# A change to a kernel

A Trainium2 kernel in raw Bass. Each change is traced through the code before it is run; then its result is given, and at the end why.

## The inputs

From the reference program:

~~~python
D_MODEL = 1024
BATCH = 1
SEQ = 256
DEPTH = 1
N_MEM = 256
SSD_EXPAND = 2
D_INNER = SSD_EXPAND * D_MODEL
SSD_HEAD_DIM = 64
SSD_HEADS = D_INNER // SSD_HEAD_DIM
SSD_GROUPS = 4
SSD_STATE = 128
CONV_WIDTH = 4
SSD_CHUNK = 128
XBC_DIM = D_INNER + 2 * SSD_GROUPS * SSD_STATE
MLA_HEADS = 16
QK_NOPE_DIM = 64
QK_ROPE_DIM = 32
QK_HEAD_DIM = QK_NOPE_DIM + QK_ROPE_DIM
V_HEAD_DIM = 64
Q_LORA_RANK = 384
KV_LORA_RANK = 256
ROPE_THETA = 10000.0
Q_BLOCK = 128
XA_HEADS = 4
XA_HEAD_DIM = D_MODEL // XA_HEADS
N_EXPERT_GROUPS = 4
EXPERTS_PER_GROUP = 8
N_EXPERTS = N_EXPERT_GROUPS * EXPERTS_PER_GROUP
TOP_K = 2
D_EXPERT = 256
RMS_EPS = 1e-6
IN_SPLITS = (D_INNER, XBC_DIM, SSD_HEADS, Q_LORA_RANK, KV_LORA_RANK, QK_ROPE_DIM, D_MODEL, D_MODEL)
IN_PROJ_DIM = D_INNER + XBC_DIM + SSD_HEADS + Q_LORA_RANK + KV_LORA_RANK + QK_ROPE_DIM + 2 * D_MODEL
PLE_DIM = 256
MIX_WIDTH = D_MODEL
HG_WIDTH = D_MODEL // 2
HG_HEADS = 4
HG_DK = HG_WIDTH // HG_HEADS
HG_CHUNK = 64
def setup_inputs(seed=0):
    out = dict(first_inputs(seed))
    for name, value in second_inputs(seed + 1).items():
        if name != "x":
            out[name + "_2"] = value
    return out
def setup_inputs(seed=0):
    import zlib
    import numpy as np
    out = dict(_drawn_inputs(seed))
    spreads = {}
    factors = {'ssd_norm': 3.183,
     'q_a_norm': 8.0,
     'kv_a_norm': 4.364,
     'norm_xattn': 5.792,
     'norm_mem': 3.575,
     'b_router_group': 22.523,
     'b_router_expert': 25.839,
     'hg_out_norm_2': 2.814,
     'norm_moe': 6.75,
     'sb_out_norm_2': 2.807}
    for name, (base, spread) in spreads.items():
        noise = np.random.default_rng([zlib.crc32(name.encode()), seed]).standard_normal(out[name].shape)
        drawn = base * np.exp(spread * noise) if base else spread * noise
        out[name] = jnp.asarray(drawn.astype(out[name].dtype))
    for name, factor in factors.items():
        out[name] = (out[name] * factor).astype(out[name].dtype)
    return out
~~~

## The kernel

This version passes the check below. Parts that the changes do not touch are left out, as marked.

~~~python
import numpy as np
import concourse.bass as bass
from concourse import mybir
F32 = mybir.dt.float32
F32R = mybir.dt.float32r
I32 = mybir.dt.int32
U8 = mybir.dt.uint8
ALU = mybir.AluOpType
ACT = mybir.ActivationFunctionType
AX = mybir.AxisListType
KB = 1024
NEG = -1.0e30
EPS = 1e-6
NRAW = 4
NSPL = 3
PIECE = 2048
def flat(x):
    if x is None:
        return []
    if isinstance(x, list):
        return [t for y in x for t in flat(y)]
    return [x]
class Prog:
    ENGINES = ("pe", "act", "dve", "pool", "sp")
    def __init__(self):
        self.q = {e: [] for e in self.ENGINES}
        self.held = {e: [] for e in self.ENGINES}
        self.count = {}
    def put(self, e, fn, after, chain=True):
        waits = flat(after) + self.held[e]
        self.held[e] = []
        if chain and e in ("act", "dve", "pool") and self.q[e]:
            waits.append((e, len(self.q[e]) - 1))
        self.q[e].append((fn, waits, None))
        return e, len(self.q[e]) - 1
    def dma(self, out, in_, sem, after=None, eng="sp"):
        waits = flat(after) + self.held[eng]
        self.held[eng] = []
        self.count[sem] = self.count.get(sem, 0) + 16
        self.q[eng].append((lambda e: e.dma_start(out, in_), waits, sem))
        return "dma", sem, self.count[sem]
    def last(self):
        return [(e, len(self.q[e]) - 1) for e in ("pe", "act", "dve", "pool") if self.q[e]]
    def barrier(self):
        for e in ("pe", "act", "dve", "pool"):
            self.held[e] += [t for t in self.last() if t[0] != e]
    def act(self, out, in_, func, after=None, chain=True, **kw):
        return self.put("act", lambda e: e.activation(out, in_, func, **kw), after, chain)
    def tt(self, out, a, b, op, after=None, chain=True):
        return self.put("dve", lambda e: e.tensor_tensor(out, a, b, op), after, chain)
    def ts(self, out, a, s1, s2, op0, op1=None, after=None):
        if op1 is None:
            return self.put("dve", lambda e: e.tensor_scalar(out, a, s1, None, op0), after)
        return self.put("dve", lambda e: e.tensor_scalar(out, a, s1, s2, op0, op1), after)
    def stt(self, out, a, s, b, op0, op1, after=None):
        return self.put("dve", lambda e: e.scalar_tensor_tensor(out=out, in0=a, scalar=s, in1=b, op0=op0, op1=op1), after)
    def red(self, out, a, op, after=None):
        return self.put("dve", lambda e: e.tensor_reduce(out, a, AX.X, op), after)
    def copy(self, out, a, after=None):
        return self.put("dve", lambda e: e.tensor_copy(out, a), after)
    def mm(self, out, lhsT, rhs, start=True, stop=True, after=None, loose=False):
        return self.put("pe", lambda e: e.matmul(out, lhsT, rhs, start=start, stop=stop, skip_group_check=loose), after)
    def tr(self, out, in_, ident, after=None):
        return self.put("pe", lambda e: e.transpose(out, in_, ident), after)
    def emit(self, nc, sems):
        need = {e: set() for e in self.ENGINES}
        plans = {}
        for e in self.ENGINES:
            seen, plan = {}, []
            for fn, waits, sem in self.q[e]:
                best = {}
                for t in waits:
                    key, n = (t[0], t[1]) if t[0] != "dma" else (("dma", t[1]), t[2])
                    if key == e and e in ("pe", "sp"):
                        continue
                    if n == "all":
                        n = self.count[t[1]]
                    best[key] = max(best.get(key, -1), n)
                todo = []
                for key, n in best.items():
                    if seen.get(key, -1) < n:
                        seen[key] = n
                        todo.append((key, n))
                        if isinstance(key, str):
                            need[key].add(n)
                plan.append((fn, todo, sem))
            plans[e] = plan
        value = {}
        for e in self.ENGINES:
            n, value[e] = 0, {}
            for i in sorted(need[e]):
                n += 1
                value[e][i] = n
        def run(e, eng):
            for i, (fn, todo, sem) in enumerate(plans[e]):
                for key, n in todo:
                    if isinstance(key, str):
                        eng.wait_ge(sems[key], value[key][n])
                    else:
                        eng.wait_ge(sems[key[1]], n)
                ins = fn(eng)
                if sem is not None:
                    ins.then_inc(sems[sem], 16)
                elif i in need[e]:
                    ins.then_inc(sems[e], 1)
        return run
class Weights:
    def __init__(self, P, raw, hi, lo, seq):
        self.P, self.raw, self.hi, self.lo, self.seq = P, raw, hi, lo, seq
        self.rec = []
        self.nload = self.nsplit = self.i = 0
        self.split_tok, self.load_tok, self.free_tok = {}, {}, {}
    def _load(self, j):
        views, n = self.seq[j][:2]
        s = j % NRAW
        tok = None
        for off, a, b, v in views:
            dst = self.raw[s][:, off:off + a * b].rearrange("p (a b) -> p a b", a=a) if len(views) == 1 else None
            if dst is None:
                tot = sum(x[2] for x in views)
                dst = self.raw[s][:, 0:a * tot].rearrange("p (a b) -> p a b", a=a)[:, :, off:off + b]
            tok = self.P.dma(dst, v, f"w{s}", after=self.split_tok.get(j - NRAW))
        self.load_tok[j] = tok
    def _split(self, j):
        n, maps = self.seq[j][1:]
        s, d = j % NRAW, j % NSPL
        raw, hi, lo = self.raw[s], self.hi[d], self.lo[d]
        for dst, src in maps or [(lambda x: x[:, 0:n], lambda x: x[:, 0:n])]:
            t = self.P.act(dst(hi), src(raw), ACT.Copy, after=[self.load_tok[j], self.free_tok.get(j - NSPL)], chain=False)
            self.split_tok[j] = self.P.tt(dst(lo), src(raw), dst(hi).bitcast(F32), ALU.subtract,
                                          after=[t, self.load_tok[j], self.free_tok.get(j - NSPL)], chain=False)
    def ahead(self):
        while self.nsplit < len(self.seq) and self.nsplit <= self.i + 2 and \
                (self.nsplit < NSPL or self.nsplit - NSPL in self.free_tok):
            while self.nload < len(self.seq) and self.nload <= self.nsplit:
                self._load(self.nload)
                self.nload += 1
            self._split(self.nsplit)
            self.nsplit += 1
        while self.nload < len(self.seq) and self.nload - NRAW < self.nsplit:
            self._load(self.nload)
            self.nload += 1
    def next(self, views, maps=None, out=None):
        kt, cols = views[0][1], sum(v[2] for v in views)
        n = kt * cols
        assert n <= PIECE
        self.rec.append((views, n, maps))
        if self.seq is None:
            i = self.i
            self.i += 1
            self.free_tok[i] = None
            d = 0
            tok = None
        else:
            i = self.i
            self.ahead()
            self.i += 1
            d = i % NSPL
            tok = self.split_tok[i]
        n = out or n
        assert n <= PIECE
        h = self.hi[d][:, 0:n].rearrange("p (a b) -> p a b", a=kt)
        l = self.lo[d][:, 0:n].rearrange("p (a b) -> p a b", a=kt)
        return h, l, tok, i
    def free(self, i, tok):
        self.free_tok[i] = tok
class Banks:
    def __init__(self, P, banks):
        self.P, self.banks, self.i = P, banks, 0
        self.tok = [None] * len(banks)
    def get(self, among=None):
        among = among or range(len(self.banks))
        among = list(among)
        b = among[self.i % len(among)]
        self.i += 1
        t, self.tok[b] = self.tok[b], None
        return b, self.banks[b], t
    def free(self, b, tok):
        self.tok[b] = flat(tok)
NCONST = 8
def constants():
    p = np.arange(128)
    ident = np.eye(128, dtype=np.float32)
# ... lines 184 to 186 left out
    tri = (p[:, None] >= p[None, :]).astype(np.float32)
# ... lines 188 to 197 left out
    cst = np.concatenate([ident, qk, sl, st, tri, perm, extra], axis=1)
    masks = np.zeros((128, 7, 128), np.float32)
    for i in range(7):
        L = 2 << i
        same = (p[:, None] // L) == (p[None, :] // L)
        masks[:, i, :] = same & ((p[:, None] % L) < L // 2) & ((p[None, :] % L) >= L // 2)
    reset = np.tile((np.arange(1024) % 64 != 0).astype(np.float32)[None, :], (128, 1))
    return {"c_mat": cst, "c_masks": masks.reshape(128, 7 * 128), "c_reset": reset}
def program(nc, I, out, P, mem, seq, taps=None):
    sb = mem["sb"]
    W = Weights(P, mem["raw"], mem["hi"], mem["lo"], seq)
    B = Banks(P, mem["ps"])
    def tap(name, ap, after):
        if taps is not None:
            t = P.dma(taps[name], ap, "taps", after=after)
            for e in ("pe", "act", "dve"):
                P.held[e].append(t)
    def kp(v, kt):
        return v.rearrange("(k p) n -> p k n", p=128)
    XUh, XUl, H, T8, T8b = mem["XUh"], mem["XUl"], mem["H"], mem["T8"], mem["T8b"]
    cst, ones = mem["cst"], mem["ones"]
    ident = cst[:, 0:128]
    n_qk, n_sl, n_st, tri, perm = (cst[:, 128 * i:128 * (i + 1)] for i in range(1, 6))
    invf, iota = cst[:, 768:769], cst[:, 776:808]
    masks = mem["masks"]
    vec = mem["vec"]
    small = mem["small"]
    R = mem["R"]
# ... lines 226 to 270 left out
    for j in range(2):
        t_dsk = P.copy(dsk[64 * j:64 * j + 64, :],
                       d32[64 * j:64 * j + 64, :].rearrange("p (i two) -> p two i", two=2)[:, j, :], after=[t_c])
    def split(h, l, src, after):
        t = P.act(h, src, ACT.Copy, after=after)
        return P.tt(l, src, h.bitcast(F32), ALU.subtract, after=[t] + flat(after))
    def rstd(src, nt, D, after):
        sq = T8[:, 0:nt, :]
        t = P.act(sq, src[:, 0:nt, :], ACT.Square, after=after)
        b, ps, tf = B.get()
        for k in range(nt):
            tm = P.mm(ps[:, 0:256], ones[:, :], sq[:, k, :], k == 0, k == nt - 1, after=[t, tf, t_ones])
        r = mem["rs"]
        t = P.act(r[:, 0, :], ps[:, 0:256], ACT.Ln, after=[tm, t_eps], scale=1.0 / D, bias=epsc)
        B.free(b, t)
        t = P.act(r[:, 1, :], r[:, 0, :], ACT.Exp, scale=-0.5)
        return r[:, 1, :], t
    def norm(src, nt, D, gain, dst, after):
        r, t = rstd(src, nt, D, after)
        for k in range(nt):
            t2 = P.stt(dst[:, k, :], src[:, k, :], gain[:, k:k + 1], r, ALU.mult, ALU.mult, after=[t, after])
        return t2
    def norm_split(src, nt, D, gain, h, l, after):
        t = norm(src, nt, D, gain, T8b, after)
        return split(h, l, T8b[:, 0:nt, :], [t])
    def triple(ps, h, l, xh, xl, kt, first, last, after, k0=0, loose=False, hl=None):
        for k in range(kt):
            st, sp = first and k == 0, last and k == kt - 1
            P.mm(ps, h(k), xh(k), st, False, after=after, loose=loose)
            P.mm(ps, h(k), xl(k), False, False, loose=loose)
            t = P.mm(ps, l(k), xh(k), False, sp, loose=loose)
        return t
    def linear(w, c0, ncol, xh, xl, kt, ready, evac, k_cols=256):
        for c in range(c0, c0 + ncol, k_cols):
            h, l, tw, i = W.next([(0, kt, k_cols, kp(w, kt)[:, :, c:c + k_cols])])
            b, ps, tf = B.get()
            nt = k_cols // 128
            for j in range(nt):
                t = triple(ps[:, 256 * j:256 * j + 256], lambda k: h[:, k, 128 * j:128 * j + 128],
                           lambda k: l[:, k, 128 * j:128 * j + 128], lambda k: xh[:, k, :], lambda k: xl[:, k, :],
                           kt, True, True, [tw, tf, ready])
            W.free(i, t)
            B.free(b, evac((c - c0) // 128, nt, ps[:, 0:256 * nt].rearrange("p (t n) -> p t n", t=nt), t))
    def linear_tok(w, c0, ncol, xh, xl, kt, ready, evac):
        for c in range(c0, c0 + ncol, 256):
            h, l, tw, i = W.next([(0, kt, 256, kp(w, kt)[:, :, c:c + 256])])
            b, ps, tf = B.get()
            for j in range(2):
                t = triple(ps[:, 256 * j:256 * j + 256], lambda k: xh[:, k, 128 * j:128 * j + 128],
                           lambda k: xl[:, k, 128 * j:128 * j + 128], lambda k: h[:, k, :], lambda k: l[:, k, :],
                           kt, True, True, [tw, tf, ready])
            W.free(i, t)
            B.free(b, evac(c - c0, ps[:, :].rearrange("p (t n) -> p t n", t=2), t))
    def transposes(dst, srcs, after):
        toks = []
        for g in range(0, len(srcs), 4):
            b, ps, tf = B.get()
            n = min(4, len(srcs) - g)
            for j in range(n):
                t = P.tr(ps[:, 128 * j:128 * j + 128], srcs[g + j], ident, after=[after, tf, t_c])
            t = P.copy(dst(g, n), ps[:, 0:128 * n].rearrange("p (a n) -> p a n", a=n), after=[t])
            B.free(b, t)
            toks.append(t)
        return toks[-1]
    b, ps, tf = B.get()
# ... lines 336 to 339 left out
    toks = []
    for d0 in range(0, 8, 2):
        b, ps, tf = B.get()
# ... lines 343 to 347 left out
    t_h = t
# ... lines 349 to 354 left out
    TWO = 2.0 * np.pi
# ... lines 356 to 359 left out
    MAGIC = 12582912.0
# ... lines 361 to 379 left out
    h, l, tw, i = W.next([(0, 8, 32, kp(w_in, 8)[:, :, 5120:5152])], rep4, 1024)
    b, ps, tf = B.get()
# ... lines 382 to 396 left out
    b, ps, tf = B.get()
# ... lines 398 to 406 left out
    def ev_lora(f, n, ps, t, base):
        for j in range(n):
            d, k = dest[base + j]
            t = P.copy(d[:, k, :], ps[:, j, :], after=[t])
        return t
    linear(w_in, 5152, 512, xh, xl, 8, t_u, lambda f, n, ps, t: ev_lora(f, n, ps, t, f))
    b, ps, tf = B.get()
    for j, (c, n, m) in enumerate(((5664, 128, None), (5792, 32, rep4))):
        h, l, tw, i = W.next([(0, 8, n, kp(w_in, 8)[:, :, c:c + n])], m, 1024)
# ... lines 416 to 423 left out
    BT, CT = R("BT", [128, 4, 256], F32, 0), R("CT", [128, 4, 256], F32, 4 * KB)
# ... lines 425 to 430 left out
    acc_tok = [None] * 4
    def ev_conv(ch, n, ps, t, put):
        toks = []
        for j in range(n):
# ... lines 435 to 457 left out
    b, ps, tf = B.get()
# ... lines 459 to 472 left out
    M = R("M", [128, 2, 8, 128], F32, 64 * KB)
    CE = R("CE", [128, 8, 128], F32, 72 * KB)
# ... lines 475 to 497 left out
        b, ps, tf = B.get()
# ... lines 499 to 510 left out
        b, ps, tf = B.get()
# ... lines 512 to 529 left out
    def ev_z(f, n, ps, t):
        s = (f // 2) % 2
        t = P.act(sz[:, 2 * s:2 * s + n, :], ps, ACT.Silu, after=[t, zt[s]])
        zt[s] = P.tt(xs[:, f:f + n, :], xs[:, f:f + n, :], sz[:, 2 * s:2 * s + n, :], ALU.mult, after=[t])
        return t
    zt = [t_y, t_y]
    linear(w_in, 0, 2048, xh, xl, 8, t_u, ev_z)
    t_z = zt[1]
# ... lines 538 to 542 left out
    G = R("G", [128, 8, 256], F32, 0)
    t_g = [None]
    def ev_gate(f, n, ps, t):
        t_g[0] = P.act(G[:, f:f + n, :], ps, ACT.Sigmoid, after=[t])
        return t_g[0]
    linear(w_in, 5824, 1024, xh, xl, 8, t_u, ev_gate)
    def ev_ssd(f, n, ps, t):
        t_g[0] = P.tt(G[:, f:f + n, :], G[:, f:f + n, :], ps, ALU.mult, after=[t, t_g0])
        return t_g[0]
# ... lines 552 to 571 left out
        h, l, tw, i = W.next([(0, 3, 384, kp(wq, 3)[:, :, 384 * q:384 * q + 384])], qmap)
        h, l = (x.rearrange("p a b -> p (a b)") for x in (h, l))
        b, ps, tf = B.get()
# ... lines 575 to 577 left out
        t2 = P.act(qn[:, 2 * q:2 * q + 2, :], ps[:, :].rearrange("p (a n) -> p a n", a=2), ACT.Copy, after=[t])
        B.free(b, t2)
        b, ps, tf = B.get()
# ... lines 581 to 588 left out
        h, l, tw, i = W.next([(0, 2, 1024, kp(wkv, 2)[:, :, 1024 * q:1024 * q + 1024])], kvmap)
# ... lines 590 to 610 left out
        b, ps, tf = B.get()
# ... lines 612 to 627 left out
    SC = 96.0 ** -0.5
# ... lines 629 to 643 left out
        ta = P.stt(Pm0[:, :, :], p0[:, :].rearrange("p (a n) -> p a n", a=4), SC, nqk4, ALU.mult, ALU.add, after=[t0, t_ptr])
# ... lines 645 to 672 left out
        b, ps, tf = B.get()
# ... lines 674 to 684 left out
    def ev_gate2(f, n, ps, t):
        t_g[0] = P.act(G2[:, f:f + n, :], ps, ACT.Sigmoid, after=[t])
        return t_g[0]
# ... lines 688 to 690 left out
    def ev_mla(f, n, ps, t):
        t = P.tt(G2[:, f:f + n, :], G2[:, f:f + n, :], ps, ALU.mult, after=[t, t_g0])
        P.tt(G[:, f:f + n, :], G[:, f:f + n, :], G2[:, f:f + n, :], ALU.add, after=[t_gs])
        t_g[0] = t_mx[0] = split(MXh[:, f:f + n, :], MXl[:, f:f + n, :], G[:, f:f + n, :], P.last())
        return t
    t_mx = [None]
    linear(I["w_mla_out"][0], 0, 1024, OAh, OAl, 8, t_oa, ev_mla)
    def ev_res(f, n, ps, t):
        t_g[0] = P.tt(H[:, f:f + n, :], H[:, f:f + n, :], ps, ALU.add, after=[t])
        return t_g[0]
    linear(I["w_o"][0], 0, 1024, MXh, MXl, 8, t_mx[0], ev_res)
    t_h = t_g[0]
# ... lines 703 to 707 left out
        b, ps, tf = B.get()
# ... lines 709 to 719 left out
    def ev_to(dst):
        def ev(f, n, ps, t):
            t_g[0] = P.act(dst[:, f:f + n, :], ps, ACT.Copy, after=[t])
            return t_g[0]
        return ev
    def ev_tok(dst):
        def ev(c, ps, t):
            t_g[0] = P.act(dst[:, :, c:c + 256], ps, ACT.Copy, after=[t])
            return t_g[0]
        return ev
# ... lines 730 to 734 left out
    PXT = [R(f"PXT{j}", [128, 4, 256], F32, (24 + 4 * j) * KB) for j in range(2)]
    OXh, OXl = R("OXh", [128, 8, 256], F32R, 0), R("OXl", [128, 8, 256], F32R, 8 * KB)
    toks = []
# ... lines 738 to 762 left out
        b, ps, tf = B.get()
# ... lines 764 to 770 left out
    t_h = t_g[0]
    tap("h2", H[:, :, :], t_h)
    P.barrier()
    t_xt = norm_split(H, 8, 1024, col["norm_moe"], XUh[:, :, :], XUl[:, :, :], [t_h])
    CBt = R("CBt", [128, 32, 256], F32, 0)
    lg = R("lg", [128, 2, 40], F32, 32 * KB)
    rt = R("rt", [128, 256], F32, 33 * KB)
    comb = R("comb", [128, 2, 128], F32, 34 * KB)
    combT = R("combT", [128, 256], F32, 35 * KB)
    h, l, tw, i = W.next([(0, 8, 4, kp(I["w_router_group"][0], 8)), (4, 8, 32, kp(I["w_router_expert"][0], 8))])
    b, ps, tf = B.get()
# ... lines 782 to 789 left out
    def first_of(dst, v, mx, n, s):
        P.ts(dst, v, mx, None, ALU.is_equal)
        P.ts(s, dst, -1000.0, 1000.0, ALU.mult, ALU.add)
        P.tt(s, s, iota[:, 0:n], ALU.add)
        P.red(rt[:, 255:256], s, ALU.min)
        return P.ts(dst, iota[:, 0:n], rt[:, 255:256], None, ALU.is_equal)
    tzc = P.put("dve", lambda e: e.memset(comb[:, :, :], 0.0), None)
    for j in range(2):
        gl, el = lg[:, j, 0:4], lg[:, j, 4:36]
        gm, ng, gs, gw = (rt[:, i:i + 1] for i in range(0, 4))
        og, s4, e4 = rt[:, 8:12], rt[:, 12:16], rt[:, 16:20]
        ein, o1, o2, s8, ea = rt[:, 24:32], rt[:, 32:40], rt[:, 40:48], rt[:, 48:56], rt[:, 56:64]
        m1, m2, dl, w2, w1, dn = (rt[:, i:i + 1] for i in range(64, 70))
        big = rt[:, 96:128].rearrange("p (g e) -> p g e", g=4)
        P.red(gm, gl, ALU.max)
# ... lines 805 to 817 left out
        first_of(o2, ea, m2, 8, s8)
        t = P.tt(dl, m2, m1, ALU.subtract)
        t = P.act(w2, dl, ACT.Exp, after=[t])
        P.ts(dn, w2, 1.0, None, ALU.add, after=[t])
        P.put("dve", lambda e, w1=w1, dn=dn: e.reciprocal(w1, dn), None)
        P.tt(w1, w1, gw, ALU.mult)
        P.tt(w2, w2, w1, ALU.mult)
        P.ts(o1, o1, w1, None, ALU.mult)
        P.stt(o1, o2, w2, o1, ALU.mult, ALU.add)
        t = P.tt(comb[:, j, 0:32].rearrange("p (g e) -> p g e", g=4), o1.unsqueeze(1).broadcast_to([128, 4, 8]),
                 og.unsqueeze(2).broadcast_to([128, 4, 8]), ALU.mult)
    b, ps, tf = B.get()
    for j in range(2):
        t2 = P.tr(ps[:, 128 * j:128 * j + 128], comb[:, j, :], ident, after=[t, tf])
    t = P.copy(combT[:, :], ps[:, 0:256], after=[t2])
    B.free(b, t)
    tap("combT", combT[0:32, :], t)
    for q in range(16):
        b, ps, tf = B.get()
        for j in range(2):
            e = 2 * q + j
            t2 = P.mm(ps[:, 256 * j:256 * j + 256], ident[0:32, e:e + 1].broadcast_to([32, 128]), combT[0:32, :], after=[t, tf])
        t_cb = P.act(CBt[:, 2 * q:2 * q + 2, :], ps[:, :].rearrange("p (a n) -> p a n", a=2), ACT.Copy, after=[t2])
        B.free(b, t_cb)
    def gated(pfx, steps, xh, xl, ready):
        hs = [R(f"{pfx}hs{j}", [128, 2, 256], F32, (40 + 2 * j) * KB) for j in range(2)]
        ah = [R(f"{pfx}ah{j}", [128, 2, 256], F32R, (44 + 2 * j) * KB) for j in range(2)]
        al = [R(f"{pfx}al{j}", [128, 2, 256], F32R, (48 + 2 * j) * KB) for j in range(2)]
        ybanks = [B.banks[4 + j] for j in range(4)]
        yfree = flat([B.tok[4 + j] for j in range(4)])
        n = len(steps)
        used = [None, None]
        def up(e):
            g, u, _, scale, ts = steps[e]
            res = []
            for w in (g, u):
                h, l, tw, i = W.next([(0, 8, 256, kp(w, 8))])
                b, ps, tf = B.get(range(4))
                for j in range(2):
                    t = triple(ps[:, 256 * j:256 * j + 256], lambda k: h[:, k, 128 * j:128 * j + 128],
                               lambda k: l[:, k, 128 * j:128 * j + 128], lambda k: xh[:, k, :], lambda k: xl[:, k, :],
                               8, True, True, [tw, tf, ready])
                W.free(i, t)
                res.append((b, ps[:, :].rearrange("p (a n) -> p a n", a=2), t))
            s = e % 2
            (bg, pg, tg), (bu, pu, tu) = res
            t = P.act(hs[s][:, :, :], pg, ACT.Silu, after=[tg, used[s]])
            B.free(bg, t)
            t = P.tt(hs[s][:, :, :], hs[s][:, :, :], pu, ALU.mult, after=[t, tu])
            B.free(bu, t)
            if scale is not None:
                t = P.tt(hs[s][:, :, :], hs[s][:, :, :], scale.unsqueeze(1).broadcast_to([128, 2, 256]), ALU.mult, after=[ts])
            return split(ah[s][:, :, :], al[s][:, :, :], hs[s][:, :, :], [t, used[s]])
        def down(e, ta):
            h, l, tw, i = W.next([(0, 2, 1024, kp(steps[e][2], 2))])
            s = e % 2
            for d in range(8):
                ps = ybanks[d // 2][:, 256 * (d % 2):256 * (d % 2) + 256]
                for k in range(2):
                    st, sp = e == 0 and k == 0 and d % 2 == 0, e == n - 1 and k == 1
                    c = slice(128 * d, 128 * d + 128)
                    P.mm(ps, h[:, k, c], ah[s][:, k, :], st, False, after=[tw, ta, yfree], loose=True)
                    P.mm(ps, h[:, k, c], al[s][:, k, :], False, False, loose=True)
                    t = P.mm(ps, l[:, k, c], ah[s][:, k, :], False, sp, loose=True)
            W.free(i, t)
            used[s] = t
            return t
        ta = up(0)
        for e in range(n):
            tb = up(e + 1) if e + 1 < n else None
            t = down(e, ta)
            ta = tb
        return [y[:, :].rearrange("p (a n) -> p a n", a=2) for y in ybanks], t
    wg, wu, wd = I["w_exp_gate"][0], I["w_exp_up"][0], I["w_exp_down"][0]
    ys, t = gated("moe", [(wg[e], wu[e], wd[e], CBt[:, e, :], t_cb) for e in range(32)], XUh, XUl, t_xt)
    for j in range(4):
        t_h = P.tt(H[:, 2 * j:2 * j + 2, :], H[:, 2 * j:2 * j + 2, :], ys[j], ALU.add, after=[t])
        B.free(4 + j, t_h)
    t_h = norm(H, 8, 1024, col["norm_final"], H, [t_h])
    tap("h3", H[:, :, :], t_h)
    P.barrier()
    reset = R("reset", [128, 1024], F32, 70 * KB)
    t_reset = P.dma(reset[:, :], I["c_reset"], "reset", after=P.last())
    t_u2 = norm_split(H, 8, 1024, col["attn_pre_norm_2"], XUh[:, :, :], XUl[:, :, :], [t_h])
    w2 = I["w_in_2"][0]
    hq, hz = R("hq", [128, 4, 256], F32, 0), R("hz", [128, 4, 256], F32, 4 * KB)
# ... lines 904 to 906 left out
    def ev_f(dst, func):
        def ev(f, n, ps, t):
            t_g[0] = P.act(dst[:, f:f + n, :], ps, func, after=[t])
            return t_g[0]
        return ev
# ... lines 912 to 939 left out
    P.stt(a(e2), a(hz), 0.0, a(e1), ALU.min, ALU.subtract, after=[t])
# ... lines 941 to 948 left out
    P.tt(a(e3), a(e3), a(e2), ALU.add, after=[t])
# ... lines 950 to 958 left out
        b, ps, tf = B.get()
# ... lines 960 to 964 left out
    for lv in range(8):
        L = 2 << lv
        m = L // 2
        X = Xs[lv % 2]
# ... lines 969 to 1014 left out
        b, ps, tf = B.get()
# ... lines 1016 to 1028 left out
    Z = R("Z", [128, 4, 384], F32, 36 * KB)
# ... lines 1030 to 1055 left out
        b, ps, tf = B.get()
# ... lines 1057 to 1068 left out
    def post(src, gain, after):
        t = norm(src, 8, 1024, gain, T8b, after)
        return P.tt(H[:, :, :], H[:, :, :], T8b[:, :, :], ALU.add)
    t_h = post(mx, col["attn_post_norm_2"], [t_g[0]])
# ... lines 1073 to 1079 left out
    ys, t = gated("ffn", [(wgu[:, 256 * c:256 * c + 256], wgu[:, 2816 + 256 * c:2816 + 256 * c + 256],
                           wdn[256 * c:256 * c + 256, :], None, None) for c in range(11)], XUh, XUl, t_u3)
    ff = R("ff", [128, 8, 256], F32, 52 * KB)
    for j in range(4):
        t2 = P.copy(ff[:, 2 * j:2 * j + 2, :], ys[j], after=[t])
        B.free(4 + j, t2)
    t_h = post(ff, col["ffn_post_norm_2"], [t2])
    tap("h5", H[:, :, :], t_h)
    t_p = P.dma(pin[:, :, :], I["p_2"][0, 0].rearrange("(t p) d -> p t d", p=128), "p", after=[t_u3])
    b, ps, tf = B.get()
# ... lines 1090 to 1095 left out
    pg = R("pg", [128, 8, 256], F32, 60 * KB)
    linear(I["ple_gate_2"][0], 0, 1024, XUh, XUl, 8, t_hx, ev_f(pg, ACT.Sigmoid))
    t_pg = t_g[0]
    def ev_ple(f, n, ps, t):
        t = P.tt(pg[:, f:f + n, :], pg[:, f:f + n, :], ps, ALU.mult, after=[t, t_pg])
        t_g[0] = P.tt(H[:, f:f + n, :], H[:, f:f + n, :], pg[:, f:f + n, :], ALU.add, after=[t_h])
        return t
    linear(I["ple_proj_2"][0], 0, 1024, PTh, PTl, 2, t_pt, ev_ple, k_cols=256)
    t_h = t_g[0]
    ot = R("ot", [128, 2, 1024], F32, 68 * KB)
    for j in range(2):
        for q in range(2):
            b, ps, tf = B.get()
            for r in range(4):
                t = P.tr(ps[:, 128 * r:128 * r + 128], H[:, 4 * q + r, 128 * j:128 * j + 128], ident, after=[t_h, tf])
            t = P.copy(ot[:, j, 512 * q:512 * q + 512], ps[:, :], after=[t])
            B.free(b, t)
        P.dma(out[0, 128 * j:128 * j + 128, :], ot[:, j, :], "out", after=[t])
    return W.rec
def build(nc, I, out, taps=None):
    base = (nc.sbuf_base + 63) // 64 * 64
    at = [base]
    used = set()
    def sb(name, shape, dt, offset=None):
        n = 1
        for s in shape[1:]:
            n *= s
        n *= 1 if dt == U8 else 4
        if offset is None:
            offset = at[0]
            at[0] += (n + 63) // 64 * 64
        return nc.alloc_sbuf_tensor_at(name, shape, dt, offset=offset)
    mem = {"sb": sb}
# ... lines 1129 to 1131 left out
    mem["XUh"], mem["XUl"] = sb("XUh", [128, 8, 256], F32R), sb("XUl", [128, 8, 256], F32R)
    mem["H"] = sb("H", [128, 8, 256], F32)
    mem["T8"] = sb("T8", [128, 8, 256], F32)
    mem["T8b"] = sb("T8b", [128, 8, 256], F32)
    mem["cst"] = sb("cst", [128, 896], F32)
    mem["ones"] = sb("ones", [128, 128], F32)
    mem["masks"] = sb("masks", [128, 896], U8)
    mem["vec"] = sb("vec", [128, 256], F32)
    mem["small"] = sb("small", [128, 64], F32)
    mem["brt"] = sb("brt", [128, 36], F32)
    mem["rs"] = sb("rs", [128, 2, 256], F32)
    mem["cs"] = sb("cs", [128, 2, 256], F32)
    mem["sm"] = sb("sm", [128, 128], F32)
    mem["lb"] = sb("lb", [128, 32], F32)
    top = nc.sbuf_usable_end // 64 * 64
    rbase = at[0]
    size = top - rbase
    made = {}
    def R(name, shape, dt, offset):
        if name not in made:
            n = 4
            for s in shape[1:]:
                n *= s
            assert offset + n <= size, (name, offset + n, size)
            made[name] = sb(name, shape, dt, rbase + offset)
        return made[name]
    mem["R"] = R
    mem["posi"] = R("posi", [128, 256], I32, 18 * KB)
    mem["ps"] = [nc.alloc_psum_tensor(f"ps{i}", [128, 512], F32) for i in range(8)]
    rec = program(nc, I, out, Prog(), mem, None, taps)
    P = Prog()
    program(nc, I, out, P, mem, rec, taps)
    sems = {n: nc.alloc_semaphore(f"s_{n}") for n in list(Prog.ENGINES) + sorted(P.count)}
    run = P.emit(nc, sems)
    with nc.Block() as block:
        @block.tensor
        def _(e):
            run("pe", e)
        @block.scalar
        def _(e):
            run("act", e)
        @block.vector
        def _(e):
            run("dve", e)
        @block.gpsimd
        def _(e):
            run("pool", e)
        @block.sync
        def _(e):
            run("sp", e)
            for n in ("out", "taps"):
                if n in P.count:
                    e.wait_ge(sems[n], P.count[n])
def kernel(**inputs):
    import concourse.bacc as bacc
    from concourse.bass_utils import run_bass_kernel_spmd
    nc = bacc.Bacc("TRN2", target_bir_lowering=False, num_devices=1)
    arrays = {f"in_{k}": np.ascontiguousarray(v) for k, v in inputs.items()}
    arrays.update({f"in_{k}": v for k, v in constants().items()})
    aps = {k[3:]: nc.dram_tensor(k, a.shape, mybir.dt.from_np(a.dtype), kind="ExternalInput").ap() for k, a in arrays.items()}
    out = nc.dram_tensor("out_0", (1, 256, 1024), F32, kind="ExternalOutput").ap()
    build(nc, aps, out)
    r = run_bass_kernel_spmd(nc, [arrays], core_ids=[0])
    return r.results[0]["out_0"]
~~~

## The check

Each version is built for the chip and then run in the instruction-level simulator with its race detector on. The run must end, and the outputs must be finite and agree with the reference within bounds. A version can fail by a data race, a semaphore race, a deadlock, NaN or inf, wrong values, a read of memory that it has not written, or a refusal by the build. The simulator fills memory that was never written with NaN and refuses most reads of bytes that still belong to an earlier tile. The race detector takes semaphore waits and drains, with what follows from them, as order. Queue order serves between TensorE's matmuls and transposes, except in the row-tile case below; on another engine it does not order a compute instruction's write after an earlier compute instruction's read, whatever the distance. It also counts as data races, when nothing orders them, two engines on one PSUM bank and 32-partition quadrant, reads included; two matmuls from different row tiles of one tiling mode into one bank and quadrant; and two Pool instructions in which different Q7 cores both read or both write the same 16 partitions, the cores being counted from each operand's start partition. A wait on an engine's compute instruction covers its earlier compute instructions. Most reads of SBUF or PSUM bytes last written under another tensor's name are refused, padding included.

## Change 1, to the kernel above

~~~diff
--- before.py
+++ after.py
@@ -14,6 +14,7 @@
 NRAW = 4
 NSPL = 3
 PIECE = 2048
+CAP = 64
 def flat(x):
     if x is None:
         return []
@@ -22,7 +23,8 @@
     return [x]
 class Prog:
     ENGINES = ("pe", "act", "dve", "pool", "sp")
-    def __init__(self):
+    def __init__(self, part):
+        self.part = part
         self.q = {e: [] for e in self.ENGINES}
         self.held = {e: [] for e in self.ENGINES}
         self.count = {}
@@ -30,9 +32,9 @@
         waits = flat(after) + self.held[e]
         self.held[e] = []
         if chain and e in ("act", "dve", "pool") and self.q[e]:
-            waits.append((e, len(self.q[e]) - 1))
+            waits.append((e, len(self.q[e]) - 1, self.part))
         self.q[e].append((fn, waits, None))
-        return e, len(self.q[e]) - 1
+        return e, len(self.q[e]) - 1, self.part
     def dma(self, out, in_, sem, after=None, eng="sp"):
         waits = flat(after) + self.held[eng]
         self.held[eng] = []
@@ -40,7 +42,7 @@
         self.q[eng].append((lambda e: e.dma_start(out, in_), waits, sem))
         return "dma", sem, self.count[sem]
     def last(self):
-        return [(e, len(self.q[e]) - 1) for e in ("pe", "act", "dve", "pool") if self.q[e]]
+        return [(e, len(self.q[e]) - 1, self.part) for e in ("pe", "act", "dve", "pool") if self.q[e]]
     def barrier(self):
         for e in ("pe", "act", "dve", "pool"):
             self.held[e] += [t for t in self.last() if t[0] != e]
@@ -70,6 +72,8 @@
             for fn, waits, sem in self.q[e]:
                 best = {}
                 for t in waits:
+                    if t[0] != "dma" and t[2] != self.part:
+                        continue
                     key, n = (t[0], t[1]) if t[0] != "dma" else (("dma", t[1]), t[2])
                     if key == e and e in ("pe", "sp"):
                         continue
@@ -85,6 +89,8 @@
                             need[key].add(n)
                 plan.append((fn, todo, sem))
             plans[e] = plan
+        for e, n, _ in self.last():
+            need[e].add(n)
         value = {}
         for e in self.ENGINES:
             n, value[e] = 0, {}
@@ -95,20 +101,23 @@
             for i, (fn, todo, sem) in enumerate(plans[e]):
                 for key, n in todo:
                     if isinstance(key, str):
-                        eng.wait_ge(sems[key], value[key][n])
+                        eng.wait_ge(sems[key + self.part], value[key][n])
                     else:
                         eng.wait_ge(sems[key[1]], n)
                 ins = fn(eng)
                 if sem is not None:
                     ins.then_inc(sems[sem], 16)
                 elif i in need[e]:
-                    ins.then_inc(sems[e], 1)
+                    ins.then_inc(sems[e + self.part], 1)
+            for key, n, _ in self.last():
+                eng.wait_ge(sems[key + self.part], value[key][n])
         return run
 class Weights:
     def __init__(self, P, raw, hi, lo, seq):
         self.P, self.raw, self.hi, self.lo, self.seq = P, raw, hi, lo, seq
         self.rec = []
         self.nload = self.nsplit = self.i = 0
+        self.limit = len(seq) if seq is not None else 0
         self.split_tok, self.load_tok, self.free_tok = {}, {}, {}
     def _load(self, j):
         views, n = self.seq[j][:2]
@@ -130,7 +139,7 @@
             self.split_tok[j] = self.P.tt(dst(lo), src(raw), dst(hi).bitcast(F32), ALU.subtract,
                                           after=[t, self.load_tok[j], self.free_tok.get(j - NSPL)], chain=False)
     def ahead(self):
-        while self.nsplit < len(self.seq) and self.nsplit <= self.i + 2 and \
+        while self.nsplit < self.limit and self.nsplit <= self.i + 2 and \
                 (self.nsplit < NSPL or self.nsplit - NSPL in self.free_tok):
             while self.nload < len(self.seq) and self.nload <= self.nsplit:
                 self._load(self.nload)
@@ -164,6 +173,14 @@
         return h, l, tok, i
     def free(self, i, tok):
         self.free_tok[i] = tok
+    def state(self):
+        return self.nload, self.nsplit, self.i, dict(self.load_tok)
+    def enter(self, P, state, limit):
+        self.P, self.limit = P, limit
+        self.nload, self.nsplit, self.i, load = state
+        self.load_tok = dict(load)
+        self.split_tok = {j: None for j in range(self.nsplit)}
+        self.free_tok = {j: None for j in range(self.i)}
 class Banks:
     def __init__(self, P, banks):
         self.P, self.banks, self.i = P, banks, 0
@@ -202,11 +219,22 @@
         same = (p[:, None] // L) == (p[None, :] // L)
         masks[:, i, :] = same & ((p[:, None] % L) < L // 2) & ((p[None, :] % L) >= L // 2)
     reset = np.tile((np.arange(1024) % 64 != 0).astype(np.float32)[None, :], (128, 1))
-    return {"c_mat": cst, "c_masks": masks.reshape(128, 7 * 128), "c_reset": reset}
-def program(nc, I, out, P, mem, seq, taps=None):
-    sb = mem["sb"]
+    slots = np.concatenate([np.tile(np.arange(256, dtype=np.float32)[None, :], (128, 1)),
+                            (128 * np.arange(16)[None, :] + p[:, None]).astype(np.float32)], axis=1)
+    return {"c_slots": slots, "c_mat": cst, "c_masks": masks.reshape(128, 7 * 128), "c_reset": reset}
+def program(nc, I, out, parts, mem, seq, bounds, taps=None):
+    P = parts["start"]
     W = Weights(P, mem["raw"], mem["hi"], mem["lo"], seq)
+    W.limit = bounds[0]
     B = Banks(P, mem["ps"])
+    ends = []
+    def enter(name, state, limit, count):
+        nonlocal P
+        P = parts[name]
+        P.count = dict(count)
+        W.enter(P, state, limit)
+        B.P = P
+        B.tok = [None] * len(B.banks)
     def tap(name, ap, after):
         if taps is not None:
             t = P.dma(taps[name], ap, "taps", after=after)
@@ -793,7 +821,16 @@
         P.tt(s, s, iota[:, 0:n], ALU.add)
         P.red(rt[:, 255:256], s, ALU.min)
         return P.ts(dst, iota[:, 0:n], rt[:, 255:256], None, ALU.is_equal)
-    tzc = P.put("dve", lambda e: e.memset(comb[:, :, :], 0.0), None)
+    slots = R("slots", [128, 272], F32, 38 * KB)
+    flag = mem["flag"]
+    posrow = R("posrow", [128, 2, 256], F32, 36 * KB)
+    ohs = R("ohs", [128, 2, 2, 32], F32, 0)
+    sel = R("sel", [128, 2, 32], F32, 1 * KB)
+    strict = R("strict", [128, 128], F32, 2 * KB)
+    rk = R("rk", [128, 2, 64], F32, 3 * KB)
+    t_slots = P.dma(slots[:, :], I["c_slots"], "slots", after=P.last())
+    P.put("dve", lambda e: e.memset(comb[:, :, :], 0.0), None)
+    P.tt(strict[:, :], ones[:, :], tri, ALU.subtract)
     for j in range(2):
         gl, el = lg[:, j, 0:4], lg[:, j, 4:36]
         gm, ng, gs, gw = (rt[:, i:i + 1] for i in range(0, 4))
@@ -822,23 +859,37 @@
         P.put("dve", lambda e, w1=w1, dn=dn: e.reciprocal(w1, dn), None)
         P.tt(w1, w1, gw, ALU.mult)
         P.tt(w2, w2, w1, ALU.mult)
-        P.ts(o1, o1, w1, None, ALU.mult)
-        P.stt(o1, o2, w2, o1, ALU.mult, ALU.add)
-        t = P.tt(comb[:, j, 0:32].rearrange("p (g e) -> p g e", g=4), o1.unsqueeze(1).broadcast_to([128, 4, 8]),
+        for k, o in enumerate((o1, o2)):
+            P.tt(ohs[:, j, k, :].rearrange("p (g e) -> p g e", g=4), o.unsqueeze(1).broadcast_to([128, 4, 8]),
                  og.unsqueeze(2).broadcast_to([128, 4, 8]), ALU.mult)
+        P.ts(comb[:, j, 0:32], ohs[:, j, 0, :], w1, None, ALU.mult)
+        P.stt(comb[:, j, 0:32], ohs[:, j, 1, :], w2, comb[:, j, 0:32], ALU.mult, ALU.add)
+        t = P.tt(sel[:, j, :], ohs[:, j, 0, :], ohs[:, j, 1, :], ALU.add)
+    b, ps, tf = B.get()
+    P.mm(ps[:, 0:32], strict[:, :], sel[:, 0, :], after=[t, tf])
+    P.mm(ps[:, 64:96], ones[:, :], sel[:, 0, :], True, False)
+    P.mm(ps[:, 64:96], strict[:, :], sel[:, 1, :], False, True)
+    P.mm(ps[:, 128:160], ones[:, :], sel[:, 0, :], True, False)
+    t = P.mm(ps[:, 128:160], ones[:, :], sel[:, 1, :], False, True)
+    P.red(rt[:, 70:71], ps[:, 128:160], ALU.max, after=[t])
+    P.copy(flag[:, 0:1], rt[:, 70:71])
+    for j in range(2):
+        t = P.stt(rk[:, j, 0:32], iota, 64.0, ps[:, 64 * j:64 * j + 32], ALU.mult, ALU.add)
+        for k in range(2):
+            P.tt(rk[:, j, 32:64], ohs[:, j, k, :], rk[:, j, 0:32], ALU.mult)
+            t = P.red(comb[:, j, 32 + k:33 + k], rk[:, j, 32:64], ALU.add)
+    B.free(b, t)
     b, ps, tf = B.get()
     for j in range(2):
         t2 = P.tr(ps[:, 128 * j:128 * j + 128], comb[:, j, :], ident, after=[t, tf])
     t = P.copy(combT[:, :], ps[:, 0:256], after=[t2])
     B.free(b, t)
     tap("combT", combT[0:32, :], t)
-    for q in range(16):
-        b, ps, tf = B.get()
-        for j in range(2):
-            e = 2 * q + j
-            t2 = P.mm(ps[:, 256 * j:256 * j + 256], ident[0:32, e:e + 1].broadcast_to([32, 128]), combT[0:32, :], after=[t, tf])
-        t_cb = P.act(CBt[:, 2 * q:2 * q + 2, :], ps[:, :].rearrange("p (a n) -> p a n", a=2), ACT.Copy, after=[t2])
-        B.free(b, t_cb)
+    b, ps, tf = B.get()
+    for k in range(2):
+        t2 = P.mm(ps[:, 256 * k:256 * k + 256], ident[0:64, 32 + k:33 + k].broadcast_to([64, 128]), combT[0:64, :], after=[t, tf])
+    t = P.copy(posrow[:, :, :], ps[:, :].rearrange("p (a n) -> p a n", a=2), after=[t2])
+    B.free(b, t)
     def gated(pfx, steps, xh, xl, ready):
         hs = [R(f"{pfx}hs{j}", [128, 2, 256], F32, (40 + 2 * j) * KB) for j in range(2)]
         ah = [R(f"{pfx}ah{j}", [128, 2, 256], F32R, (44 + 2 * j) * KB) for j in range(2)]
@@ -889,10 +940,164 @@
             ta = tb
         return [y[:, :].rearrange("p (a n) -> p a n", a=2) for y in ybanks], t
     wg, wu, wd = I["w_exp_gate"][0], I["w_exp_up"][0], I["w_exp_down"][0]
-    ys, t = gated("moe", [(wg[e], wu[e], wd[e], CBt[:, e, :], t_cb) for e in range(32)], XUh, XUl, t_xt)
-    for j in range(4):
-        t_h = P.tt(H[:, 2 * j:2 * j + 2, :], H[:, 2 * j:2 * j + 2, :], ys[j], ALU.add, after=[t])
-        B.free(4 + j, t_h)
+    def add_y(ys, t):
+        for j in range(4):
+            P.tt(H[:, 2 * j:2 * j + 2, :], H[:, 2 * j:2 * j + 2, :], ys[j], ALU.add, after=[t])
+    def dense():
+        for q in range(16):
+            b, ps, tf = B.get()
+            for j in range(2):
+                e = 2 * q + j
+                t2 = P.mm(ps[:, 256 * j:256 * j + 256], ident[0:32, e:e + 1].broadcast_to([32, 128]), combT[0:32, :], after=[t, tf])
+            t_cb = P.act(CBt[:, 2 * q:2 * q + 2, :], ps[:, :].rearrange("p (a n) -> p a n", a=2), ACT.Copy, after=[t2])
+            B.free(b, t_cb)
+        add_y(*gated("moe", [(wg[e], wu[e], wd[e], CBt[:, e, :], t_cb) for e in range(32)], XUh, XUl, None))
+    def sparse():
+        XTh, XTl = R("XTh", [128, 2, 1024], F32R, 0), R("XTl", [128, 2, 1024], F32R, 8 * KB)
+        Pg = [R(f"Pg{i}", [128, 2, 256], F32R, (16 + 2 * i) * KB) for i in range(2)]
+        PT = [R(f"PT_{i}", [128, 256], F32R, (20 + i) * KB) for i in range(2)]
+        ah = [R(f"spah{i}", [128, 2, 128], F32R, (22 + i) * KB) for i in range(4)]
+        al = [R(f"spal{i}", [128, 2, 128], F32R, (26 + i) * KB) for i in range(4)]
+        hs = [R(f"sphs{i}", [128, 2, 64], F32, 30 * KB + 512 * i) for i in range(2)]
+        pg = R("pgrp", [128, 8, 2, 2], F32, 31 * KB)
+        wsl = R("wsl", [128, 16], F32, 31 * KB + 512)
+        eq = [R(f"speq{i}", [128, 256], F32, (32 + i) * KB) for i in range(2)]
+        Xgh = [R(f"Xgh{i}", [128, 8, 256], F32R, (40 + 16 * i) * KB) for i in range(2)]
+        Xgl = [R(f"Xgl{i}", [128, 8, 256], F32R, (48 + 16 * i) * KB) for i in range(2)]
+        Yh = [XUh[:, 4 * i:4 * i + 4, :].rearrange("p a n -> p (a n)") for i in range(2)]
+        Yl = [XUl[:, 4 * i:4 * i + 4, :].rearrange("p a n -> p (a n)") for i in range(2)]
+        iota256, sid = slots[:, 0:256], slots[:, 256:272]
+        ybanks = [B.banks[4 + j] for j in range(4)]
+        dbanks = [B.banks[2], B.banks[3]]
+        for i in range(4):
+            o = 64 * (1 - i % 2)
+            for x in (ah[i], al[i]):
+                t_z = P.ts(x[:, :, o:o + 64], ones[:, 0:128].rearrange("p (a n) -> p a n", a=2), 0.0, None, ALU.mult,
+                           after=[t_slots])
+        for g in range(8):
+            t_pg = P.ts(pg[:, g, :, :], comb[:, :, 32:34], -256.0 * g, None, ALU.add)
+        for j in range(2):
+            for q in range(2):
+                b, ps, tf = B.get(range(4))
+                for r in range(4):
+                    t = P.tr(ps[:, 128 * r:128 * r + 128], T8b[:, 4 * q + r, 128 * j:128 * j + 128], ident, after=[tf])
+                c = slice(512 * q, 512 * q + 512)
+                t_xt = split(XTh[:, j, c], XTl[:, j, c], ps[:, :], [t])
+                B.free(b, t_xt)
+        used = [None] * 4
+        ready = {}
+        def gather(g):
+            s = g % 2
+            for j in range(2):
+                P.ts(eq[j][:, :], iota256, pg[:, g, j, 0:1], None, ALU.is_equal)
+                t = P.stt(Pg[s][:, j, :], iota256, pg[:, g, j, 1:2], eq[j][:, :], ALU.is_equal, ALU.add, after=used)
+            b, ps, tf = B.get(range(2))
+            for r in range(2):
+                for j in range(2):
+                    t2 = P.mm(ps[:, 2 * r:2 * r + 2], Pg[s][:, j, 128 * r:128 * r + 128].bitcast(F32),
+                              comb[:, j, 4 * g + 2 * r:4 * g + 2 * r + 2], j == 0, j == 1, after=[t, tf])
+            for r in range(2):
+                for o in range(2):
+                    p = slice(64 * o, 64 * o + 64)
+                    t3 = P.act(wsl[p, 2 * g + r:2 * g + r + 1], ps[p, 2 * r + o:2 * r + o + 1], ACT.Copy, after=[t2])
+            B.free(b, t3)
+            toks = [t3]
+            for x, X, eng in ((XTh, Xgh, "act"), (XTl, Xgl, "dve")):
+                for q in range(4):
+                    b, ps, tf = B.get(range(2))
+                    for r in range(2):
+                        for j in range(2):
+                            k = 2 * q + r
+                            t2 = P.mm(ps[:, 256 * r:256 * r + 256], x[:, j, 128 * k:128 * k + 128], Pg[s][:, j, :],
+                                      j == 0, j == 1, after=[t, tf, t_xt])
+                    v = ps[:, :].rearrange("p (a n) -> p a n", a=2)
+                    if eng == "act":
+                        t3 = P.act(X[s][:, 2 * q:2 * q + 2, :], v, ACT.Copy, after=[t2])
+                    else:
+                        t3 = P.copy(X[s][:, 2 * q:2 * q + 2, :], v, after=[t2])
+                    B.free(b, t3)
+                toks.append(t3)
+            ready[g] = toks
+        def up(e):
+            g, s = e // 4, (e // 4) % 2
+            c = slice(64 * (e % 4), 64 * (e % 4) + 64)
+            b, ps, tf = B.get(range(2))
+            for n, w in enumerate((wg[e], wu[e])):
+                h, l, tw, i = W.next([(0, 8, 256, kp(w, 8))])
+                for j in range(2):
+                    m = 2 * n + j
+                    t = triple(ps[:, 64 * m:64 * m + 64], lambda k: h[:, k, 128 * j:128 * j + 128],
+                               lambda k: l[:, k, 128 * j:128 * j + 128], lambda k: Xgh[s][:, k, c], lambda k: Xgl[s][:, k, c],
+                               8, True, True, [tw, tf, ready[g]])
+                W.free(i, t)
+            v = ps[:, 0:256].rearrange("p (a n) -> p a n", a=4)
+            x, u = hs[e % 2], e % 4
+            o = slice(64 * (e % 2), 64 * (e % 2) + 64)
+            t = P.act(x[:, :, :], v[:, 0:2, :], ACT.Silu, after=[t])
+            t = P.tt(x[:, :, :], x[:, :, :], v[:, 2:4, :], ALU.mult, after=[t])
+            B.free(b, t)
+            return split(ah[u][:, :, o], al[u][:, :, o], x[:, :, :], [t, used[u]])
+        def down(e, ta):
+            h, l, tw, i = W.next([(0, 2, 1024, kp(wd[e], 2))])
+            u, odd = e % 4, e % 2 == 1
+            for f in range(2):
+                c = slice(512 * f, 512 * f + 512)
+                for k in range(2):
+                    P.mm(dbanks[f][:, :], ah[u][:, k, :], h[:, k, c], not odd and k == 0, False,
+                         after=[tw, ta, t_z, None if odd else B.tok[2:4]])
+                    P.mm(dbanks[f][:, :], al[u][:, k, :], h[:, k, c], False, False)
+                    t = P.mm(dbanks[f][:, :], ah[u][:, k, :], l[:, k, c], False, odd and k == 1)
+            W.free(i, t)
+            used[u] = t
+            return t
+        back = [None, None]
+        def leave(p, t):
+            s, w = p % 2, wsl[:, p:p + 1]
+            P.ts(eq[0][:, :], posrow[:, 0, :], sid[:, p:p + 1], None, ALU.is_equal)
+            P.stt(PT[s][:, :], posrow[:, 1, :], sid[:, p:p + 1], eq[0][:, :], ALU.is_equal, ALU.add, after=[back[s]])
+            for f in range(2):
+                c = slice(512 * f, 512 * f + 512)
+                ta = P.act(Yh[s][:, c], dbanks[f][:, :], ACT.Copy, after=[t, back[s]], scale=w)
+                td = P.stt(Yl[s][:, c], dbanks[f][:, :], w, Yh[s][:, c].bitcast(F32), ALU.mult, ALU.subtract, after=[ta])
+                B.tok[2 + f] = [td]
+            return td
+        def scatter(p, t):
+            s = p % 2
+            for d in range(8):
+                ps = ybanks[d // 2][:, 256 * (d % 2):256 * (d % 2) + 256]
+                c = slice(128 * d, 128 * d + 128)
+                P.mm(ps, Yh[s][:, c], PT[s][:, :], p == 0 and d % 2 == 0, False, after=[t], loose=True)
+                t2 = P.mm(ps, Yl[s][:, c], PT[s][:, :], False, p == 15, loose=True)
+            back[s] = t2
+            return t2
+        gather(0)
+        ta, late = up(0), None
+        for e in range(32):
+            if e % 4 == 1 and e < 28:
+                gather(e // 4 + 1)
+            tb = up(e + 1) if e < 31 else None
+            if late:
+                scatter(*late)
+                late = None
+            t = down(e, ta)
+            ta = tb
+            if e % 2 == 1:
+                late = (e // 2, leave(e // 2, t))
+        t = scatter(*late)
+        add_y([y[:, :].rearrange("p (a n) -> p a n", a=2) for y in ybanks], t)
+    state, count = W.state(), P.count
+    ends.append(W.i)
+    enter("sparse", state, bounds[1], count)
+    sparse()
+    after_sparse, n_sparse = W.state(), dict(P.count)
+    if seq is None:
+        W.rec = W.rec[:state[2]]
+    enter("dense", state, bounds[1], count)
+    dense()
+    ends.append(W.i)
+    assert W.state()[:3] == after_sparse[:3] and P.count == n_sparse
+    enter("end", W.state(), bounds[2], P.count)
+    t_h = None
     t_h = norm(H, 8, 1024, col["norm_final"], H, [t_h])
     tap("h3", H[:, :, :], t_h)
     P.barrier()
@@ -1111,7 +1316,7 @@
             t = P.copy(ot[:, j, 512 * q:512 * q + 512], ps[:, :], after=[t])
             B.free(b, t)
         P.dma(out[0, 128 * j:128 * j + 128, :], ot[:, j, :], "out", after=[t])
-    return W.rec
+    return W.rec, ends + [W.i]
 def build(nc, I, out, taps=None):
     base = (nc.sbuf_base + 63) // 64 * 64
     at = [base]
@@ -1143,6 +1348,7 @@
     mem["cs"] = sb("cs", [128, 2, 256], F32)
     mem["sm"] = sb("sm", [128, 128], F32)
     mem["lb"] = sb("lb", [128, 32], F32)
+    mem["flag"] = sb("flag", [128, 4], I32)
     top = nc.sbuf_usable_end // 64 * 64
     rbase = at[0]
     size = top - rbase
@@ -1158,11 +1364,22 @@
     mem["R"] = R
     mem["posi"] = R("posi", [128, 256], I32, 18 * KB)
     mem["ps"] = [nc.alloc_psum_tensor(f"ps{i}", [128, 512], F32) for i in range(8)]
-    rec = program(nc, I, out, Prog(), mem, None, taps)
-    P = Prog()
-    program(nc, I, out, P, mem, rec, taps)
-    sems = {n: nc.alloc_semaphore(f"s_{n}") for n in list(Prog.ENGINES) + sorted(P.count)}
-    run = P.emit(nc, sems)
+    names = ("start", "sparse", "dense", "end")
+    rec, bounds = program(nc, I, out, {n: Prog(n) for n in names}, mem, None, (0, 0, 0), taps)
+    parts = {n: Prog(n) for n in names}
+    program(nc, I, out, parts, mem, rec, bounds, taps)
+    total = parts["end"].count
+    sems = {n: nc.alloc_semaphore(f"s_{n}") for n in [e + n for n in names for e in Prog.ENGINES[:4]] + sorted(total)}
+    runs = {n: p.emit(nc, sems) for n, p in parts.items()}
+    flag = mem["flag"]
+    def run(name, e):
+        runs["start"](name, e)
+        most = e.value_load(flag[0:1, 0:1])
+        with e.If(most > CAP):
+            runs["dense"](name, e)
+        with e.If(most <= CAP):
+            runs["sparse"](name, e)
+        runs["end"](name, e)
     with nc.Block() as block:
         @block.tensor
         def _(e):
@@ -1180,8 +1397,8 @@
         def _(e):
             run("sp", e)
             for n in ("out", "taps"):
-                if n in P.count:
-                    e.wait_ge(sems[n], P.count[n])
+                if n in total:
+                    e.wait_ge(sems[n], total[n])
 def kernel(**inputs):
     import concourse.bacc as bacc
     from concourse.bass_utils import run_bass_kernel_spmd
~~~

### Trace

1. Diff in order.
 - `CAP = 64`. `Prog(part)`: engine tokens gain a part name.
 - `emit` skips engine tokens of another part, adds the last instruction of each of PE, ACT, DVE and Pool to `need`, and ends every engine's run with waits on all of them.
 - `Weights`: `limit`, `state`, `enter`.
 - New input `c_slots`. `program` takes four parts.
 - Router: `ohs`, `sel`, `strict`, `rk`, `slots`, `posrow`, `flag`; one bank for ranks, one for `posrow`.
 - `dense()` is the old path. `sparse()` is new: banks 0,1 for gather/up, 2,3 for down, 4-7 for the result.
 - `build`: 16 engine semaphores, `value_load`, two `If`s.

2. Does dropping cross-part tokens lose an order? Each engine, SP included, finishes `start` with `wait_ge(sems[key + self.part], value[key][n])` for PE, ACT, DVE and Pool where present. `need[e].add(n)` precedes the `value` numbering, so each such n has a number. PE also waits on its own last instruction. Everything earlier on those engines is covered. DMA tokens are not filtered (`t[0] != "dma"`), and a fresh `seen` only repeats waits.

3. Weights at the boundary. In `start`, `nsplit` stops at `bounds[0]` = `W.i`; loads run on while `nload - 4 < nsplit`. `enter` copies `load_tok`, so the first split in either branch waits on its DMA. A load j in `sparse` whose j-4 was split in `start` has a None token, but SP has waited for all of `start`. No two unordered loads of different pieces share a `w{s}` count.

4. Do the branches take the same weights? Dense: gate0, up0, gate1, up1, down0, and so on. Sparse `up` loops `(wg[e], wu[e])`, with `up(e + 1)` before `down(e)` and `free` after each piece: the same order. At the last piece L-1, `limit` gives `nsplit` = L in both. `rec` is cut back to `state[2]` before dense records. The assertion holds, and so do the DMA counts at the join.

5. Ranks. `strict = ones - tri` is 1 for p<q, so `strict.T @ sel` counts earlier tokens. Half 1 adds `ones.T @ sel0`. Columns 0, 64 and 128 match the readers `64*j` and 128:160. Each start flag comes after the preceding group in the bank is complete. Position = 64e + rank, at most 2047, exact in fp32. `flag` gets the maximum count as int32; every engine loads it after its closing waits.

6. `posrow`: columns 32 and 33 of `comb` become rows of `combT`; columns 34 and up were memset to 0. `ident[0:64, 32+k]` picks the row over K=64. All 64 rows are written.

7. Overlays in KiB: XTh 0-8, XTl 8-16, Pg 16-20, PT 20-22, ah 22-26, al 26-30, hs 30-31, pgrp 31, wsl 31.5, eq 32-34, comb 34, combT 35, posrow 36-38, slots 38 to 39 plus 64 bytes, Xg 40-72. eq covers `lg` and `rt`, which sparse no longer reads. XT covers ohs, sel, strict and rk, all finished in `start`. XUh/XUl are reused as Yh/Yl; sparse takes its input from `T8b`, which `norm_split` filled.

8. Space in bytes. With raw/hi/lo as 10 buffers of 8192 (allocation lines left out), fixed use is 122880 + 11200 = 134080; flag makes 134144. The largest visible R end is 76 KiB = 77824, total 211968 against about 212992, less an unseen base. The added cost is 64 bytes; sparse itself ends at 72 KiB. No visible overflow.

9. `gather`, first and middle trips. g=0: Pg[0] is built from `pg[:,0,j,k]`; DVE waited on `t_slots` in the zeroing `ts`. g=2 at e=5 rewrites Pg[0] `after=used`, with used[0] the down(4) token, later on PE than gather 0. Xgh[0] is rewritten after a matmul of gather 2, later than up(3). g=7 comes at e=25, before up(28). wsl column 2g+r on half o takes expert 4g+2r+o: correct.

10. Is `hs[e%2]` overwritten early? Of the other engines, Silu(e) waits only on PE up(e). PE down(e-2) precedes up(e) and waits `ta`, the DVE subtract that reads `hs` for e-2. Closed. `ah[u]` waits used[u], down(e-4); its other half is zeroed, and `t_z` is waited.

11. Down banks. The even expert starts with k==0; the odd expert adds into complementary 64 rows and stops. `leave(0)`: ACT reads bank 2, then DVE reads it `after=[ta]`, while ACT may read bank 3: different banks. The next even down waits `B.tok[2:4]`. Before e=0, four transpose groups over `range(4)` touched each bank once and left tokens in 2 and 3.

12. Scatter. p=0: start on even d clears the bank bits, so odd d overwrites its half. PT and Yl are on DVE, and td waits ACT's Yh. Rewriting Yh[s] and PT[s] at p waits back[s] from scatter(p-2), issued earlier. p=15 runs after the loop and stops. PT matches `sid` = 128p + partition with 64e + rank. Empty slots carry zeros and weight 0.

13. Branch choice. Dense is taken if a count exceeds 64; the mean is 512/32 = 16, but scaled router biases skew it. In dense nothing waits on `t_slots`, and `Z` at 36-42 KiB later covers those bytes. Is that a race? It could be one only on the dense path. In sparse DVE waits for it, and the part-end waits pass that on. The count cannot be formed from the printed lines.

14. Operands: ACT Copy with a [128,1] fp32 scale suits the engine; the F32R writes come from ACT/DVE; Pool is unused; fp32 writes to the partition-64 half of wsl read the same half of PSUM.

15. The riskiest new access in sparse is the reuse of `hs` and banks 2,3 across engines, closed by down's wait on `ta` and by `B.tok[2:4]`. What remains is the unwaited slots DMA if routing picks dense, and the slim space margin. The forecast is a pass.

Verdict before the run: it passes the check (chance of passing: 77 in 100).

### Result

The version passed the check.

## Why change 1 passed

A near version failed with a data race:

~~~text
RaceCondition: Single-core race (core 0)
WRITE(he2_181) without proper synchronization with prior op READ(flag_135) which is Pool_sequencer instruction #20, but this WRITE is only synchronized with Pool_sequencer instructions through #17.
Prior Instruction I-22378 :  PL TensorLoad wait:S[s_poolstart]>=6 out=[R[Pool_tmp_load_flag_135_22377]] in=[dt.int32@flag_135_set:[[4, 1], [1, 1]]] 
Current Instruction I-21748 : DVE TensorTensor wait:S[s_dveend]>=41 out=[dt.float32@he2_181_set:[[1024, 128], [1, 1024]]] in=[dt.float32@he1_180_set:[[1024, 128], [1, 1024]], dt.float32@lb_73_set+24:[[32, 128], [1, 4], [0, 256]]] op=AluOpType.max  update:S[s_dveend]++1
~~~

From that version to this one:

~~~diff
--- before.py
+++ after.py
@@ -823,5 +823,5 @@
         return P.ts(dst, iota[:, 0:n], rt[:, 255:256], None, ALU.is_equal)
     slots = R("slots", [128, 272], F32, 38 * KB)
-    flag = R("flag", [128, 4], I32, 39 * KB + 512)
+    flag = mem["flag"]
     posrow = R("posrow", [128, 2, 256], F32, 36 * KB)
     ohs = R("ohs", [128, 2, 2, 32], F32, 0)
@@ -1349,4 +1349,5 @@
     mem["sm"] = sb("sm", [128, 128], F32)
     mem["lb"] = sb("lb", [128, 32], F32)
+    mem["flag"] = sb("flag", [128, 4], I32)
     top = nc.sbuf_usable_end // 64 * 64
     rbase = at[0]
@@ -1371,5 +1372,5 @@
     sems = {n: nc.alloc_semaphore(f"s_{n}") for n in [e + n for n in names for e in Prog.ENGINES[:4]] + sorted(total)}
     runs = {n: p.emit(nc, sems) for n, p in parts.items()}
-    flag = mem["R"]("flag", [128, 4], I32, 39 * KB + 512)
+    flag = mem["flag"]
     def run(name, e):
         runs["start"](name, e)
~~~

The weakest place is the branch flag. `value_load(flag[0:1, 0:1])` runs on every queue, Pool included, after that queue's closing waits for `start`. Those waits order the load behind `P.copy(flag[:, 0:1], rt[:, 70:71])`. Nothing printed signals that Pool's load is done: it is not in `Prog`, so no `then_inc` follows it, and no printed line puts a later `Prog` instruction on Pool. A later write to the same bytes would therefore be unordered.

This version removes any such write. `mem["flag"] = sb("flag", [128, 4], I32)` takes fixed space below `rbase`, so no `R` overlay covers it and its one printed writer is the copy in `start`.

The near version put `flag` in the overlay region at `39 * KB + 512`. There `he2_181`, 4096 bytes per partition, covered it. The message names the pair: Pool TensorLoad of `flag_135`, instruction #20, against a DVE TensorTensor write that is "only synchronized with Pool_sequencer instructions through #17". The DVE wait `S[s_dveend]>=41` says nothing about Pool.

The deciding rule comes from the message: a write must be ordered after another engine's earlier read of the same bytes. The Trainium skill's architecture page agrees that engines are ordered only through semaphores.

On a chip. No chip run of this version is shown, and a pass in the simulator leaves that open.

The trace in hindsight. The forecast was right, but its reasons close this risk only partly. Step 5 orders the flag's write before its loads; no step asks what may overwrite the flag after Pool's load. Step 8 places it in fixed space only to count bytes.

Step 14, "Pool is unused", is false: Pool executes the flag load, the very read in the message. Step 5, "at most 2047", holds when counts stay within 64, but need not when a count is larger. `start` computes positions before the branch, and a rank of up to 255 gives 31*64+255 = 2239, still exact in fp32.

Step 8 rested on left-out allocation lines; the build settles its space doubt. Step 13's doubt, the slots DMA against `Z` on the dense path, stays open: which branch ran is not printed.

To carry over. When raw Bass code adds a register load of an SBUF flag on several queues, check every later write to the flag's bytes, overlays included, for an order after each queue's load, not only that the flag was written before the loads.
